# A change to a kernel

A Trainium2 kernel in Tile. Each change is traced through the code before it is run; then its result is given, and at the end why.

## The inputs

From the reference program:

~~~python
D_MODEL = 1024
BATCH = 1
SEQ = 256
DEPTH = 2
GRID_W = 64
CTX_LEN = 256
EPS = 1e-6
F32 = jnp.float32
D_MIX = D_MODEL
N_MIXERS = 4
D_GROUP = D_MIX // N_MIXERS
HY_ORDER = 2
HY_HEADS = 4
HY_SHORT = 3
HY_EMB = 33
HY_BANDS = (HY_EMB - 1) // 2
HY_FFN = 64
HY_TARGET = 1e-2
HY_FAST_PCT = 0.3
HY_SLOW_PCT = 1.5
GM_CHUNK = 128
GM_HEADS = 4
CV_WIDTH = 31
CV_GROUPS = 4
MLA_HEADS = 4
MLA_NOPE = 64
MLA_ROPE = 32
MLA_V = 64
MLA_Q_RANK = 192
MLA_KV_RANK = 128
ROPE_BASE = 10000.0
ATTN_BLOCK = 128
N_EXPERTS = 16
N_EXPERT_GROUPS = 4
EXPERTS_PER_GROUP = N_EXPERTS // N_EXPERT_GROUPS
TOP_K = 2
GROUP_SCORE_TOPK = 2
D_EXPERT = 512
HY_COLS = (HY_ORDER + 1) * D_GROUP
GM_COLS = 2 * D_GROUP
CV_COLS = 2 * D_GROUP
MQ_COLS = MLA_Q_RANK
MKV_COLS = MLA_KV_RANK + MLA_ROPE
HY_OFF = 0
GM_OFF = HY_OFF + HY_COLS
CV_OFF = GM_OFF + GM_COLS
MQ_OFF = CV_OFF + CV_COLS
MKV_OFF = MQ_OFF + MQ_COLS
IN_COLS = MKV_OFF + MKV_COLS
kernel_name = "hybrid_hymba_flow_block"
~~~

The reference program's inputs, by name, type and shape:

~~~text
x: float32 [1, 256, 1024]
c: float32 [1, 1024]
ctx: float32 [1, 256, 1024]
c_ctx: float32 [1024]
ada_w: float32 [2, 1024, 6144]
ada_b: float32 [2, 6144]
norm1_g: float32 [2, 1024]
norm2_g: float32 [2, 1024]
w_in: float32 [2, 1024, 2144]
hy_short_w: float32 [2, 3, 768]
hy_short_b: float32 [2, 768]
hy_f_w1: float32 [2, 33, 64]
hy_f_b1: float32 [2, 64]
hy_f_freq: float32 [2, 64]
hy_f_w2: float32 [2, 64, 64]
hy_f_b2: float32 [2, 64]
hy_f_w3: float32 [2, 64, 1024]
hy_bias: float32 [2, 2, 256]
gm_ln_g: float32 [2, 256]
gm_ln_b: float32 [2, 256]
gm_ws: float32 [2, 4, 128, 128]
gm_bs: float32 [2, 4, 128]
cv_dw_w: float32 [2, 31, 256]
cv_dw_b: float32 [2, 256]
cv_ln_g: float32 [2, 256]
cv_ln_b: float32 [2, 256]
mla_qa_norm: float32 [2, 192]
w_uq: float32 [2, 192, 384]
mla_kva_norm: float32 [2, 128]
w_ukv: float32 [2, 128, 512]
mix_norm_g: float32 [2, 1024]
w_out: float32 [2, 1024, 1024]
w_router: float32 [1024, 16]
router_bias: float32 [16]
exp_w_gate: float32 [2, 16, 1024, 512]
exp_w_up: float32 [2, 16, 1024, 512]
exp_w_down: float32 [2, 16, 512, 1024]
final_norm_g: float32 [1024]
~~~

## The kernel

This version passes the check below. Parts that the changes do not touch are left out, as marked.

~~~python
import math
from contextlib import ExitStack
import numpy as np
import concourse.bass as bass
import concourse.tile as tile
from concourse import mybir
from concourse._compat import with_exitstack
F32 = mybir.dt.float32
F32R = mybir.dt.float32r
I32 = mybir.dt.int32
AF = mybir.ActivationFunctionType
OP = mybir.AluOpType
AX = mybir.AxisListType
ET = mybir.EngineType
PSUM = bass.MemoryType.PSUM
DRAM = bass.MemoryType.DRAM
D = 1024
L = 256
NE = 16
EPS = 1e-6
CH = 2048
RING = 2
ARING = 3
WIDE, WIDER = (3, 4), (4, 0)
BANKS = {"tp": 1, "md": 1, "pj": 2, "sc": 2, "ob": 2}
ORDER = (0, 1, 6, 7, 4, 5, 2, 3)
MANUAL = {ET.PE}
SLOTS = (24, 24)
BLK = 64
QSCALE = 1.0 / math.sqrt(96.0)
TWO_PI_HI = 6.28125
TWO_PI_LO = 2.0 * math.pi - 6.28125
MAGIC = 12582912.0
PI_IN = 3.1415925
T_CONST, T_CONST2 = 9.0, 17.0
T_X = (14.3, 15.8, 22.0, 23.5)
T_ADA = (7.5, 13.0, 20.5, 26.0, 29.0, 32.0, 38.0, 41.0)
def _offsets(parts):
    at, out = 0, {}
    for name, n in parts:
        out[name] = (at, n)
        at += n
    return out, at
CONST, NCONST = _offsets([
# ... lines 45 to 48 left out
NFIRST, NLATE = CONST["df"][0], CONST["di"][0]
FCONST, NFCONST = _offsets([("kx0", 256), ("ki0", 256), ("dec", 512)])
PAR, NPAR = _offsets([
# ... lines 52 to 55 left out
FPAR, NFPAR = _offsets([("fq", 1), ("b1", 1), ("b2", 1), ("w1", 64), ("w2", 64), ("pad", 125), ("zt", 256),
                        ("w3", 1024)])
MISC, NMISC = _offsets([("ct", 256), ("n1g", 16), ("n2g", 16), ("adab", 192), ("wr", 256), ("rb", 16)])
PIECES = [["ckv", "mix", "cq0", "cva0", "cvb0", "hv0", "hx0", "hx1", "cva1", "cvb1", "hx2", "hx3", "gmu0",
# ... lines 60 to 62 left out
RANKS = [(7, 2, 2, 1, 3, 4, 2, 8), (4, 4, 2, 1, 2, 6, 4, 8)]
TURNS = [4 * (p % 4) + 3 - p // 4 for p in range(NE)]
class Loom:
    def __init__(self):
        self.t, self.tasks, self.events, self.spent = 0.0, [], {}, 0.0
    def add(self, gen, rank):
        self.tasks.append([rank, len(self.tasks), gen, self.t, None])
    def fire(self, name, delay=0.0):
        self.events[name] = self.t + self.spent + delay
# ... lines 72 to 100 left out
def hybrid_block_kernel(ctx: ExitStack, tc: tile.TileContext, xin, const, fconst, par, fpar, misc, fng,
                        ada, win, wout, exps, out, dump=None, upto=99):
    nc = tc.nc
    P = 128
    kc = ctx.enter_context(tc.tile_pool(name="kc", bufs=1))
    ring = ctx.enter_context(tc.tile_pool(name="ring", bufs=1))
    psp = ctx.enter_context(tc.tile_pool(name="psp", bufs=1, space=PSUM))
    drp = ctx.enter_context(tc.tile_pool(name="drp", bufs=1, space=DRAM))
    def right(name, bufs=1):
        return tc.tile_pool(name=name, bufs=bufs, side="right")
    def bank(tag="tp"):
        return psp.tile([P, 512], F32, name="b_" + tag, tag=tag, bufs=BANKS[tag])
    class Ring:
        def __init__(self, pool, size, tag=None):
            self.pool, self.size, self.tag, self.users = pool, size, tag, []
        def next(self, n):
            self.users.append(n)
            if self.tag is None:
                return self.pool[(len(self.users) - 1) % self.size]
            return self.pool.tile([P, CH], F32, name="w", tag=self.tag, bufs=self.size)
    class Stream:
        def __init__(self, *rings):
            self.rings = list(rings)
            self.plan, self.held = [], {}
            self.emitted = self.taken = 0
            self.released = {-1}
        def pump(self, most=1 << 30):
            while self.emitted < len(self.plan) and most:
# ... lines 129 to 141 left out
                self.emitted += 1
        def take(self, *spec):
            assert self.plan[self.taken] == spec, (self.plan[self.taken], spec)
            self.taken += 1
            return self.held.pop(self.taken - 1)
        def done(self, n=1, skip=0):
            held = [i for i in range(self.taken) if i not in self.released]
            self.released.update(held[skip:skip + n])
            self.pump()
    def source(kind, l, a):
        if kind == "ada":
            return ada[l * 24 + a]
        if kind == "win":
            return win[l, :, a * CH:min((a + 1) * CH, 17 * D)]
        if kind == "wout":
            return wout[l * 4 + a]
        return exps[l * NE * 6 + a]
    main = Stream(Ring(ring, RING, "w"))
# ... lines 160 to 167 left out
    def mm(out_, lhsT, rhs, **kw):
        n = 1
        for d in rhs.shape[1:]:
            n *= d
        cols = lhsT.shape[1]
        tiles = (4 if cols <= 32 else 2 if cols <= 64 else 1) if "tile_position" in kw else 1
        if lhsT.dtype == F32:
            loom.spent += max(n * 4 / 2400.0, 0.21) / tiles
        else:
            loom.spent += max(n / 2400.0, 0.06)
        nc.tensor.matmul(out_, lhsT=lhsT, rhs=rhs, **kw)
    def transpose(out_, in_, idn):
        loom.spent += 0.215
        nc.tensor.transpose(out_, in_, idn)
    def open_wide(name, size, mods_too=True):
        main.rings.append(Ring(ctx_wide.enter_context(tc.tile_pool(name=name, bufs=size)), size, "w"))
        if mods_too:
            main.rings.append(Ring(ring, ARING, "m"))
        main.pump()
    def close_wide():
        del main.rings[1:]
        ctx_wide.close()
    ctx_wide, late_ctx = ExitStack(), ExitStack()
    cst = kc.tile([P, NCONST], F32, name="cst")
    msc = kc.tile([P, NMISC], F32, name="msc")
    def C(name, a=0, b=None):
        at, n = CONST[name]
        return cst[:, at + a:at + (n if b is None else b)]
    def MS(name, a=0, b=None):
        at, n = MISC[name]
        return msc[:, at + a:at + (n if b is None else b)]
    ident = C("ident")
    ones = C("ones")
    mT = [kc.tile([P, 6, 8, 2], F32, name=f"mT{l}") for l in range(2)]
    half = kc.tile([P, 1], F32, name="half")
    nc.gpsimd.memset(half, -0.5)
    def inv_sqrt(pool, src, n, tag):
        r = pool.tile([P] + list(src.shape[1:]), F32, name=tag)
        nc.vector.tensor_scalar(r, src, 1.0 / n, EPS, op0=OP.mult, op1=OP.add)
        nc.gpsimd.tensor_tensor(r, r, half.to_broadcast(list(r.shape)) if len(r.shape) == 2 else
                                half[:, None, :].to_broadcast(list(r.shape)), op=OP.pow)
        return r
    rr = {"n": 0}
    def copy(dst, src):
        rr["n"] += 1
        if rr["n"] % 2:
            nc.scalar.activation(dst, src, AF.Copy)
        else:
            nc.vector.tensor_copy(dst, src)
    rowp = ctx.enter_context(tc.tile_pool(name="rowp", bufs=2))
    rp = ctx.enter_context(tc.tile_pool(name="rp", bufs=1))
    def mod_cols(l, a):
# ... lines 220 to 227 left out
        r = rowp.tile([P, L], F32, name="rows")
# ... lines 229 to 233 left out
        at = l * 96 + a * 4
        nc.vector.tensor_tensor(mT[l][:, v, 2 * i:2 * i + 2].rearrange("p q c -> p (q c)"), b[:, :4],
                                MS("adab", at, at + 4), op=OP.add)
    def mod_first():
        for a, t in zip(ada_first, T_ADA):
            yield ("at", t)
            yield from mod_cols(0, a)
            loom.fire(f"mod{a}", 0.5)
    def mod_rest():
        yield "h"
        for l, cols in ((0, ada_rest), (1, ada_first + ada_rest)):
            for a in cols:
                yield from mod_cols(l, a)
                yield 4.0
    def bcast(v, h, c):
        b = bank("ob")
        for q in range(4):
            nc.tensor.matmul(b[:, q * P:(q + 1) * P], lhsT=v[:, 4 * h + q, c:c + 1].to_broadcast([P, P]), rhs=ident,
                             start=True, stop=True)
        return b
    hbuf = drp.tile([512, D], F32, name="hbuf")
    ybuf = drp.tile([1024, D], F32, name="ybuf")
    kbuf = drp.tile([P, 5, 512], F32, name="kbuf")
    xres = {}
    fcs = {}
    def spectra(l, slot, KS):
        fs, w3 = fcs[f"fs{l}"], fcs[f"w3{l}"]
        def sine(src, b0):
            a = slot("sna")
            n = a[:64, L:]
            a = a[:64, :L]
            nc.vector.tensor_scalar(a, src, fs[:64, b0:b0 + 1], fs[:64, 0:1], op0=OP.add, op1=OP.mult)
            nc.vector.tensor_scalar(n, a, 1.0 / (2.0 * math.pi), MAGIC, op0=OP.mult, op1=OP.add)
            nc.vector.tensor_scalar(n, n, -MAGIC, None, op0=OP.add)
            nc.vector.scalar_tensor_tensor(a, n, -TWO_PI_HI, a, op0=OP.mult, op1=OP.add)
            nc.vector.scalar_tensor_tensor(a, n, -TWO_PI_LO, a, op0=OP.mult, op1=OP.add)
            nc.vector.tensor_scalar(a, a, PI_IN, -PI_IN, op0=OP.min, op1=OP.max)
            nc.scalar.activation(n, a, AF.Sin)
            return n
# ... lines 273 to 317 left out
        def spectrum(i, mat, src):
            b = bank("sc")
            for tt in range(2):
                mm(b, lhsT=mat(tt), rhs=src[tt].rearrange("p o c -> p (o c)"), start=(tt == 0), stop=(tt == 1))
            nc.vector.tensor_mul(KS[i], b, rn)
# ... lines 323 to 336 left out
    def mix(l):
        T = 4 if l == 0 else 2
        N = T * P
        S = N // L
        with ExitStack() as mctx:
# ... lines 342 to 348 left out
            def slot(name):
                return sl.tile([P, 512], F32, name=name, tag="sl")
            def seg(ap, w=L):
                return ap.rearrange("p (s t) -> p s t", t=w)
            pr = pp.tile([P, NPAR], F32, name="pr")
            def R(name, a=0, b=None):
                at, n = PAR[name]
                return pr[:, at + a:at + (n if b is None else b)]
            KS = [pp.tile([P, 512], F32, name=f"KS{i}") for i in range(5)]
            xs = []
            loom.events.clear()
            if l == 0:
                for t in range(4):
                    xres[t] = xp.tile([P, D], F32, name=f"x{t}")
                fs = [slot("fs") for _ in range(2)]
                w3 = [wp.tile([P, D], F32, name="w3", tag="wh") for _ in range(2)]
                fc = wp.tile([P, D], F32, name="fc", tag="wl")
# ... lines 366 to 390 left out
                def late_loads():
                    yield ("at", 33.0)
                    zero = slot("zero")
                    nc.gpsimd.memset(zero, 0.0)
                    nc.gpsimd.dma_start(ybuf.rearrange("(p r) (a d) -> p (r a) d", p=P, d=512),
                                        zero[:, None, :].to_broadcast([P, 16, 512]))
                    main.pump()
                    nc.sync.dma_start(pr, par[l])
                    nc.sync.dma_start(cst[:, NLATE:], const[:, NLATE:])
# ... lines 400 to 405 left out
            hh = hp.tile([P, 8, 512], F32R, name="hh", tag="hh")
            hl = hp.tile([P, 8, 512], F32R, name="hl", tag="hl")
            def rms(x):
                st = sm.tile([P, 2, 6], F32, name="st2")
                for h in range(2):
                    nc.vector.bn_stats(st[:, h], x[:, h * 512:(h + 1) * 512])
                mv = sm.tile([P, 2], F32, name="mv2")
                nc.vector.bn_aggr(mv, st)
                m = sm.tile([P, 1], F32, name="ms")
                nc.vector.scalar_tensor_tensor(m, mv[:, 0:1], mv[:, 0:1], mv[:, 1:2], op0=OP.mult, op1=OP.add)
                return inv_sqrt(sm, m, 1.0, "r1")
            def norm():
                ss = sm.tile([P, 4, 2], F32, name="ss", bufs=1)
                for t in range(4):
# ... lines 420 to 424 left out
                    else:
                        for h in range(2):
                            nc.scalar.activation(slot("junk"), src[h], AF.Square, accum_out=ss[:, t, h:h + 1])
                        s1 = sm.tile([P, 1], F32, name="s1")
# ... lines 429 to 439 left out
                aT = sm.tile([P, 8, 2], F32, name="aT", bufs=1)
# ... lines 441 to 476 left out
            def split(src, n=D):
                if l == 0:
                    wh = wp.tile([P, D], F32R, name="wh", tag="wh")
                    wl = wp.tile([P, D], F32R, name="wl", tag="wl")
                else:
                    ws = wp.tile([P, 2, D], F32R, name="ws", tag="ws")
                    wh, wl = ws[:, 0], ws[:, 1]
                nc.scalar.activation(wh[:, :n], src, AF.Copy)
                nc.gpsimd.tensor_tensor(wl[:, :n], src, wh[:, :n].bitcast(F32), op=OP.subtract)
                return wh, wl
            def mm3(dst, lhs, rhs, first, last, shared=False):
                for i, (a, b_) in enumerate(((0, 0), (1, 0), (0, 1))):
                    mm(dst, lhsT=lhs[a], rhs=rhs[b_], start=first and i == 0, stop=last and i == 2,
                       skip_group_check=shared)
# ... lines 491 to 509 left out
            def tok_bcast(r, g, width):
                b = bank()
                for t in range(width // P):
                    mm(b[:, t * P:(t + 1) * P], lhsT=r[:, g, t:t + 1].to_broadcast([P, P]), rhs=ident,
                       start=True, stop=True)
                return b
# ... lines 516 to 521 left out
            def into(t_, n):
                def f(b):
                    nc.scalar.activation(t_[:, :n], b[:, :n], AF.Copy)
                return f
            def short(i):
                def f(b):
                    zt = slot("zc")
                    z = seg(zt[:, :N])
                    p = seg(b[:, :N])
                    nc.scalar.activation(z, p, AF.Identity, bias=R("hsb", i, i + 1),
                                         scale=R("hsw", i * 3 + 1, i * 3 + 2))
                    nc.vector.scalar_tensor_tensor(z[:, :, 1:], p[:, :, :L - 1], R("hsw", i * 3, i * 3 + 1),
                                                   z[:, :, 1:], op0=OP.mult, op1=OP.add)
                    nc.vector.scalar_tensor_tensor(z[:, :, :L - 1], p[:, :, 1:], R("hsw", i * 3 + 2, i * 3 + 3),
                                                   z[:, :, :L - 1], op0=OP.mult, op1=OP.add)
                    zc[i] = zt
                return f
            def gate_a(i):
                def f(b):
                    gl = sm.tile([P, S, L + 30], F32, name="gl", bufs=2)
                    nc.gpsimd.memset(gl[:, :, 0:15], 0.0)
                    nc.gpsimd.memset(gl[:, :, L + 15:L + 30], 0.0)
                    nc.scalar.activation(gl[:, :, 15:L + 15], seg(b[:, :N]), AF.Copy)
                    gates[i] = gl
                return f
            def gate_b(i):
                def f(b):
                    sg = slot("sg")
                    nc.scalar.activation(sg[:, :N], b[:, :N], AF.Sigmoid)
                    gl = gates[i]
                    nc.gpsimd.tensor_tensor(gl[:, :, 15:L + 15], gl[:, :, 15:L + 15], seg(sg[:, :N]), op=OP.mult)
                    act_ = slot("cacc")
                    ac = seg(act_[:, :N])
                    nc.vector.tensor_scalar(ac, gl[:, :, 0:L], R("cvw", i * 31, i * 31 + 1), R("cvb", i, i + 1),
                                            op0=OP.mult, op1=OP.add)
                    cacc[i] = act_
                    gates[i] = ac, gl
                    loom.fire(f"gate{i}", 2.0)
                return f
            def taps(i):
                yield f"gate{i}"
                ac, gl = gates[i]
                for j in range(1, 31):
                    nc.vector.scalar_tensor_tensor(ac, gl[:, :, j:j + L], R("cvw", i * 31 + j, i * 31 + j + 1),
                                                   ac, op0=OP.mult, op1=OP.add)
                    if j % 2 == 0:
                        yield 2.0 if l == 0 else 1.2
                loom.fire(f"cvb{i}", 1.0)
            def gelu_u(i):
                def f(b):
                    g = slot("gu")
                    nc.scalar.activation(g[:, :N], b[:, :N], AF.Gelu_apprx_tanh)
                    gu[i] = g
                return f
# ... lines 576 to 623 left out
            def attention():
# ... lines 625 to 660 left out
                def qproj(m, n):
                    b = bank()
                    mm(b[:, :n], lhsT=R("uq", m * P, (m + 1) * P), rhs=cq0[:, :n], start=True, stop=False)
                    mm(b[:, :n], lhsT=R("uq", 512 + m * P, 512 + (m + 1) * P)[:64], rhs=mixs[:64, :n],
                       start=False, stop=True)
                    return b
# ... lines 667 to 683 left out
                def unit(s, h, qt):
# ... lines 685 to 693 left out
                    mx = sm.tile([P, 3], F32, name="mx", bufs=6)
# ... lines 695 to 738 left out
            def hyena():
# ... lines 740 to 742 left out
                for o in range(2):
# ... lines 744 to 754 left out
                    Y = {}
                    def KB(i):
                        return KS[i][:, o * L:(o + 1) * L][:, None, :].to_broadcast([P, S, L])
                    for m in range(2):
                        U = []
# ... lines 760 to 817 left out
            def conv_norm():
                yield "cv0"
                yield "cv1"
                yield from group(2, [cacc[0], cacc[1]])
            def spatial():
                yield "gv1"
                vn = []
                for m in range(T // 2):
                    v2 = slot("vn")
                    nc.scalar.activation(v2, vb[m], AF.Gelu_apprx_tanh)
                    for t in range(2):
                        v = v2[:, t * L:(t + 1) * L]
                        st = sm.tile([P, 6], F32, name="st")
                        nc.vector.bn_stats(st, v)
                        mv = sm.tile([P, 2], F32, name="mv")
# ... lines 833 to 855 left out
            def group(g, ys):
                r = yield from tok_inv([[(y, P, N) for y in ys]], L, "ry")
                b = tok_bcast(r, 0, N)
                for i in range(2):
                    if dump is not None:
                        dump(f"raw{l}_{g}_{i}", ys[i][:, :N])
                    y = slot("y32")
                    nc.vector.scalar_tensor_tensor(y[:, :N], ys[i][:, :N], R("mixg", 2 * g + i, 2 * g + i + 1), b[:, :N],
                                                   op0=OP.mult, op1=OP.mult)
                    ys32[2 * g + i] = y
                yield 1.5
# ... lines 867 to 886 left out
            if l == 0:
                yh = hp.tile([P, 8, 512], F32R, name="yh", tag="hh")
                yl = hp.tile([P, 8, 512], F32R, name="yl", tag="hl")
            else:
                y2 = hp.tile([P, 16, N], F32R, name="y2", tag="hh")
# ... lines 892 to 898 left out
            if l:
                hp2 = ctx_wide.enter_context(tc.tile_pool(name="hx", bufs=1))
                hx = [hp2.tile([P, T, D], F32R, name=n) for n in ("hxh", "hxl")]
                hx.append(hp2.tile([P, T, 4, BLK], F32R, name="ohf"))
                hf2 = hp.tile([P, 2, CH], F32, name="hf2", tag="hl")
                hf = hf2[:, 0].rearrange("p (t d) -> p t d", t=T)
            def spare():
                if l:
                    w2 = hp.tile([P, 2, CH], F32, name="w2", tag="hh")
                    main.rings += [Ring(wp, 2, "ws"), Ring([w2[:, 0], w2[:, 1]], 2)]
                    main.pump()
# ... lines 910 to 915 left out
    def four_onehots(dst, pd, g):
        for t in range(dst.shape[1]):
            nc.vector.tensor_tensor(dst[:, t], C("iota")[:, None, :BLK].to_broadcast([P, 4, BLK]),
                                    pd[:, t].rearrange("p (i r) -> p i r", r=4)[:, :, 3 - g:4 - g].to_broadcast([P, 4, BLK]),
                                    op=OP.is_equal)
    def four_fetch(dst, hx, oh, parts):
        T = oh.shape[1]
        for q in parts:
            b = bank("ob")
            for k in range(2):
                at = (2 * q + k) * P
                for i in range(2 * T):
                    nc.tensor.matmul(b[:, k * 256:(k + 1) * 256], lhsT=hx[i % 2][:, i // 2, at:at + P],
                                     rhs=oh[:, i // 2].rearrange("p i s -> p (i s)"), start=(i == 0), stop=(i == 2 * T - 1))
            copy(dst[q // 2][:, q % 2 * 2:q % 2 * 2 + 2].rearrange("p k i s -> p (k i s)"), b)
    def project(l, T, S, yh, yl, split, mm3, hx, hf, hp, spare):
        N = T * P
        V = nc.vector
        with ExitStack() as pctx:
            sb = pctx.enter_context(right(f"sb{l}"))
            ar = sb.tile([P, 8, 2], F32, name="ar")
# ... lines 937 to 940 left out
            wra = sb.tile([P, S, 8, 32], F32, name="wra")
            sw = sb.tile([P, S, 16], F32, name="sw")
# ... lines 943 to 949 left out
            a2, s2 = [[sb.tile([P, D], F32, name=f"{n}{c}") if l == 0 else xres[2 + i] for c in range(S)]
                      for i, n in enumerate(("a2", "s2"))]
            ssq = sb.tile([P, T, 4], F32, name="ssq")
            lg = bank("md")
            if hf is None:
                hf = sb.tile([P, T, D], F32, name="hf")
            def after(q, bs_, g1):
                qs = slice(q * L, (q + 1) * L)
                for t in range(T):
                    o = sb.tile([P, L], F32, name="o", bufs=2)
                    V.tensor_mul(o, bs_[t // 2][:, (t % 2) * L:(t % 2 + 1) * L], g1[:, t // 2])
                    (nc.gpsimd if t % 2 and q < 3 else V).tensor_tensor(xres[t][:, qs], xres[t][:, qs], o, op=OP.add)
                    nc.scalar.activation(sb.tile([P, L], F32, name="junk"), xres[t][:, qs], AF.Square,
# ... lines 963 to 965 left out
                for j in range(2):
# ... lines 967 to 970 left out
                    hk = sb.tile([P, N], F32, name="hk", tag="hk", bufs=2)
# ... lines 972 to 978 left out
            def rt(name, *shape, pool=sb):
                return pool.tile([P, 4] + list(shape), F32, name=name, tag=name)[:, :T]
            late = None
            for q in range(4):
                w = main.take("wout", l, q)
                bs_ = [bank(("pj", "sc")[q % 2]) for _ in range(T // 2)]
                g1 = sb.tile([P, S, L], F32, name="g1", bufs=2)
# ... lines 986 to 1018 left out
            lgs = sb.tile([P, N], F32, name="lgs", tag="hk", bufs=2)
# ... lines 1020 to 1062 left out
            M = rt("M", 16)
# ... lines 1064 to 1097 left out
            else:
                bf = bank("sc")
                for t in range(T):
                    q = sb.tile([P, BLK], F32, name="oh0", bufs=3)
                    V.tensor_scalar(q, C("iota2", 0, BLK), pd[:, t, TURNS[0]:TURNS[0] + 1], None, op0=OP.is_equal)
# ... lines 1103 to 1109 left out
            if l == 0:
                g = sb.tile([P, 512], F32, name="g0", tag="hk", bufs=2)
                nc.scalar.activation(g, bf, AF.Copy)
            b = bank()
            for t in range(T):
                for k in range(2):
                    q = sb.tile([P, P], F32, name="q1h", tag="q1h", bufs=4)
# ... lines 1117 to 1119 left out
            idx = rp.tile([P, 33], I32, name="idx", tag="idx")
# ... lines 1121 to 1123 left out
            gc = rp.tile([P, 2, 16], F32, name="gc", tag="gc")
# ... lines 1125 to 1127 left out
            if l == 0:
                h0 = rp.tile([P, 8, BLK], F32, name="h0", tag="h0")
# ... lines 1130 to 1138 left out
            cnt = rp.tile([P, 16], I32, name="cnt", tag="cnt")
            V.tensor_copy(cnt, b2[:, :16])
            if dump is not None:
                dump(f"sc{l}", sc.rearrange("p t e -> p (t e)"))
                dump(f"gw{l}", gw.rearrange("p t e -> p (t e)"))
                dump(f"M{l}", Mf)
        return dict(cnt=cnt, idx=idx, gc=gc, pd=pd, pk=pk, rk=rk, hx=hx, h0=h0)
    def to_index(dst, src, n, w, pool):
        e = pool.tile([P, w], F32, name="ixe")
        nc.vector.tensor_scalar(e[:n], src, 0.0, 1e6, op0=OP.is_equal, op1=OP.mult)
        nc.vector.scalar_tensor_tensor(dst, src, -1.0, e[:n], op0=OP.add, op1=OP.add)
    sT = kc.tile([P, 8, 32], F32, name="sT")
    xp = ctx.enter_context(tc.tile_pool(name="xp", bufs=1))
    def moe(l, cnt, idx, gc, pd, pk, rk, hx, h0):
        T = 4 if l == 0 else 2
        N = T * P
        S = N // L
        V = nc.vector
        with ExitStack() as mctx:
            ep = mctx.enter_context(right(f"ep{l}"))
            ew = mctx.enter_context(right(f"ew{l}", 2))
            if l == 0:
                G = [ep.tile([P, D], F32, name=f"G{i}") for i in range(2)]
                Y = [ep.tile([P, D], F32, name=f"Y{i}") for i in range(3)]
                HE = [ep.tile([P, 8, P], F32, name=f"HE{i}") for i in range(2)]
                for g in G + Y:
                    nc.gpsimd.memset(g, 0.0)
            def fill(g, ix):
                nc.gpsimd.indirect_dma_start(out=g, out_offset=None, in_=hbuf[:, :],
                                             in_offset=bass.IndirectOffsetOnAxis(ap=ix, axis=0),
                                             bounds_check=N - 1, oob_is_err=False)
            def count(e):
                return nc.values_load(cnt[0:1, e:e + 1], engines=[ET.Pool], min_val=0, max_val=N)
            def gather(p):
                e = TURNS[p]
                with tc.If(count(e) > BLK) as branch:
                    fill(G[p % 2], idx[:, e:e + 1])
                with branch.Else():
                    fill(G[p % 2][:BLK], idx[:BLK, e:e + 1])
            if l == 0:
                fill(G[1], idx[:, TURNS[1]:TURNS[1] + 1])
                with tc.If(count(TURNS[0]) > BLK):
                    fill(Y[2][BLK:], idx[:BLK, 32:33])
                gather(2)
            if WIDER[l]:
                open_wide(f"wider{l}", WIDER[l], False)
            if l == 0:
                g2 = [ep.tile([P, D], F32, name=f"g2{c}") for c in range(S)]
            else:
                g2f = ep.tile([P, 512], F32, name="g2f")
# ... lines 1189 to 1201 left out
            def onehot(e, cols, off=None):
                qs = []
                for t in range(T):
                    q = ew.tile([P, cols.shape[1]], F32R if l else F32, name=f"oh{t}", tag=f"oh{t}", bufs=1)
                    if off is None:
                        V.tensor_scalar(q, cols, pd[:, t, e:e + 1], None, op0=OP.is_equal)
                    else:
                        V.tensor_scalar(q, cols, off, pd[:, t, e:e + 1], op0=OP.add, op1=OP.is_equal)
                    qs.append(q)
                return qs
            def to_slots(h, b):
                copy(h.rearrange("p k s -> p (k s)"), b)
            def fetch(oh):
                h = rp.tile([P, 8, BLK], F32, name="hO", tag="h0")
                for j in range(4):
                    b = bank("ob")
                    for k in range(2):
                        at = (2 * j + k) * P
                        for i in range(2 * T):
                            nc.tensor.matmul(b[:, k * 256:(k + 1) * 256], lhsT=hx[i % 2][:, i // 2, at:at + P],
                                             rhs=oh[i // 2], start=(i == 0), stop=(i == 2 * T - 1))
                    copy(h[:, 2 * j:2 * j + 2], b.rearrange("p (k s) -> p k s", s=256)[:, :, :BLK])
                return h
            def turn(g, s0, n, tag="hE", part=None, h=None):
                if h is None:
                    h = ew.tile([P, 8, n], F32, name=tag, tag=tag, bufs=2 if tag == "hE" else 1)
# ... lines 1228 to 1237 left out
                return h
            def mm_in(w, h, s0=0, tag="pj"):
                b = bank(tag)
                for k in range(8):
                    for j in range(2):
                        at = (k % 2) * D + j * 512
                        x = h[k // 4][:, k % 4] if isinstance(h, list) else h[:, k, s0:s0 + BLK]
                        nc.tensor.matmul(b[64 * j:64 * j + 64], lhsT=x,
                                         rhs=w[k // 2][:, at:at + 512],
                                         start=(k == 0), stop=(k == 7), tile_position=(0, 64 * j))
                return b
            def act(b, gate, more=""):
                a = AM[bool(more) ^ turn_ % 2] if l else ew.tile([P, 512], F32, name="am", tag="am" + more, bufs=1)
                nc.scalar.activation(a[64:], b[:64], AF.Silu)
                V.scalar_tensor_tensor(a[64:], a[64:], gate[64:], b[64:], op0=OP.mult, op1=OP.mult)
                return a
            def spin(a, more="", aT=None):
                b = bank()
                for f in range(4):
                    nc.tensor.transpose(b[:, f * 64:(f + 1) * 64], a[64:, f * P:(f + 1) * P], ident[64:, 64:])
                if l:
                    aT = AT[turn_ % 2]
                elif aT is None:
                    aT = ew.tile([P, 4, 64], F32, name="aTe", tag="aTe" + more, bufs=1 if more else 2)
                copy(aT.rearrange("p f s -> p (f s)"), b[:, :256])
                return aT
            def mm_out(w, aT, b=None, between=None):
                b = bank("ob") if b is None else b
                for f in range(4):
                    if f == 2 and between:
                        between()
                    for j in range(2):
                        at = (f % 2) * D + j * 512
                        nc.tensor.matmul(b[64 * j:64 * j + 64], lhsT=aT[:, f, :], rhs=w[4 + f // 2][:, at:at + 512],
                                         start=(f == 0), stop=(f == 3), tile_position=(0, 64 * j))
                return b
            def rows(b, y):
                nc.scalar.activation(y[:, :512], b[:64], AF.Copy)
                V.tensor_copy(y[:, 512:], b[64:])
            def scatter(y, ix):
                nc.gpsimd.indirect_dma_start(out=ybuf[:2 * N, :],
                                             out_offset=bass.IndirectOffsetOnAxis(ap=ix, axis=0),
                                             in_=y, in_offset=None, bounds_check=2 * N - 1, oob_is_err=False)
            def spread(oh, tag="ohT"):
                b = bank("md")
                for t in range(T):
                    if l:
                        for j in range(2):
                            nc.tensor.matmul(b[64 * j:64 * j + 64, t * P:(t + 1) * P], lhsT=oh[t][:, :BLK].bitcast(F32),
                                             rhs=ident, start=True, stop=True, tile_position=(0, 64 * j))
                    else:
                        nc.tensor.transpose(b[:, t * P:(t + 1) * P], oh[t], ident)
                o = OT[((tag == "ohT1" and last) + turn_) % 3] if l else ew.tile([P, N], F32R, name=tag, tag=tag, bufs=1)
                nc.scalar.activation(o, b[:, :N], AF.Copy)
                return o
            def scale(oh, tag):
                b = bank("ob")
                for t in range(T):
                    for j in range(2):
                        nc.tensor.matmul(b[64 * j:64 * j + 64], lhsT=oh[t][:, :BLK],
                                         rhs=g2[t // 2][:, j * 512:(j + 1) * 512],
                                         start=(t == 0), stop=(t == T - 1), tile_position=(0, 64 * j))
                u = ew.tile([P, 512], F32, name="u", tag=tag, bufs=1)
                nc.scalar.activation(u, b, AF.Copy)
                return u
            def parts(b, tag="go", u=None):
                yf = u
                if l:
                    yf = ew.tile([P, 512], F32, name="yf", tag="yf", bufs=1)
                V.tensor_mul(yf, b, g2f if l else u)
                st = ST[((tag == "go" and last) + turn_) % 2] if l else ew.tile([P, D], F32R, name="st", tag=tag, bufs=1)
                for h in range(2):
                    a, o = slice(64 * h, 64 * h + 64), slice(64 - 64 * h, 128 - 64 * h)
                    cs = slice(h * 512, (h + 1) * 512)
                    nc.scalar.activation(st[a, cs], yf[a], AF.Copy)
                    V.tensor_tensor(st[o, cs], yf[a], st[a, cs].bitcast(F32), op=OP.subtract)
                return st
            def add(*blocks, only=None):
                for t in range(T) if only is None else only:
                    for h in range(2):
                        cs = slice(h * 512, (h + 1) * 512)
                        b = bank("ob")
                        for i, (st, ohT) in enumerate(blocks):
                            nc.tensor.matmul(b, lhsT=ohT[:, t * P:(t + 1) * P], rhs=st[:, cs],
                                             start=(i == 0), stop=(i == len(blocks) - 1))
                        V.tensor_tensor(xres[t][:, cs], b, xres[t][:, cs], op=OP.add)
            def block(e, w, h, gate, oh, ix, y):
                if local(e):
                    ohT = spread(oh, "ohT1")
                u = scale(oh, "u1") if l == 0 and local(e) else None
                b = mm_out(w, spin(act(mm_in(w, h, tag="md"), gate, "1"), "1"))
                if local(e):
                    add((parts(b, u=u), ohT))
                else:
                    rows(b, y[:BLK])
                    scatter(y[:BLK], ix)
            def overflow(e, w, cv, start, y):
                off = ew.tile([P, 1], F32, name="off", tag="off")
                V.memset(off, float(start))
                def another():
                    cols = C("iota2", 0, P * (1 + l))
                    b = bank()
                    for t in range(T):
                        for k in range(2):
                            q = ew.tile([P, P], F32, name="q1h", tag="q1h")
                            V.tensor_scalar(q, cols[:, :P], off, pk[:, t, k:k + 1], op0=OP.add, op1=OP.is_equal)
                            nc.tensor.matmul(b[:, :3], lhsT=q, rhs=rk[k][:, t, :, e],
                                             start=(t == 0 and k == 0), stop=(t == T - 1 and k == 1))
                    gate = ew.tile([P, 1], F32, name="gate", tag="gate")
                    V.tensor_copy(gate, b[:, 2:3])
                    oh = onehot(e, cols, off) if local(e) else None
                    ix = ew.tile([BLK, 2], I32, name="ixo", tag="ixo")
                    if l:
                        h = fetch(oh)
                    else:
                        to_index(ix, b[:BLK, :2], BLK, 2, ew)
                        nc.gpsimd.memset(y[BLK:], 0.0)
                        fill(y[BLK:], ix[:, 0:1])
                        h = turn(y, BLK, BLK, "hO")
                    block(e, w, h, gate, oh, ix[:, 1:2], y)
                    V.tensor_scalar(off, off, float(BLK), None, op0=OP.add)
                if l == 0:
                    with tc.For_i(start, cv, BLK):
                        another()
                else:
                    another()
                    with tc.If(cv > start + BLK):
                        another()
            if l == 0:
                last_h = HE[0].rearrange("p k s -> p (k s)")
                pairs = [(G[0], Y[0]), (G[1], last_h), (Y[2], Y[0]), (last_h, G[0])]
            def load(t):
                for k, y in enumerate(pairs[t]):
                    nc.sync.dma_start(y, ybuf[k * N + t * P:k * N + (t + 1) * P, :])
            def collect(t):
                y, z = pairs[t]
                nc.gpsimd.tensor_tensor(y, y, z, op=OP.add)
                V.tensor_mul(y, y, g2[t // 2])
                V.tensor_add(xres[t], xres[t], y)
                if t < 2:
                    load(t + 2)
            def local(e):
                return l or e == TURNS[-1]
            def third():
                p3 = ew.tile([P, 4, 2], F32, name="p3", tag="p3", bufs=1)[:, :T]
                V.tensor_scalar(p3, pk, float(-P), None, op0=OP.add)
                b = bank()
                for t in range(T):
                    for k in range(2):
                        q = ew.tile([P, P], F32, name="q1h", tag="q1h")
# ... lines 1388 to 1390 left out
                ix = ep.tile([BLK, 32], I32, name="ix3")
                to_index(ix, b[:BLK, :32], BLK, 32, ew)
                g = ep.tile([P, 16], F32, name="g3")
                V.tensor_copy(g[BLK:], b[:BLK, 32:48])
                return ix, g
            PE_ = {ET.PE}
            engs = [ET.PE, ET.DVE, ET.Activation] + ([] if l else [ET.Pool, ET.SP])
            h = h0
            w = aT = owed = None
            for p, e in enumerate(TURNS if l == 0 else []):
                last = p == NE - 1
                if 0 < p < NE - 2:
                    gather(p + 2)
                cv = nc.values_load(cnt[0:1, e:e + 1], engines=engs, min_val=0, max_val=N)
                pw, w = w, [main.take("exp", l, 6 * e + q) for q in range(6)]
                pT, aT = aT, ew.tile([P, 4, 64], F32, name="aTe", tag="aTe")
                prev = bank("sc") if p else None
                def leave():
                    y, ix = Y[(p - 1) % 3], idx[:, 16 + TURNS[p - 1]:17 + TURNS[p - 1]]
                    rows(prev, y[:BLK])
                    with tc.If(count(TURNS[p - 1]) > BLK) as branch:
                        scatter(y, ix)
                    with branch.Else():
                        scatter(y[:BLK], ix[:BLK])
                if last:
                    with tc.manual_schedule(engines=PE_):
                        mm_out(pw, pT, prev)
                    leave()
                    for t in range(2):
                        load(t)
                    oh = onehot(e, C("iota2", 0, P))
                    u = scale(oh, "u")
                Z = Y[(p + 1) % 3]
                if p == 2:
                    gates()
                with tc.manual_schedule(engines=PE_):
                    b0 = mm_in(w, h)
                    if p == 0:
                        ix3, g3 = third()
                    a0 = act(b0, gc[:, 0, e:e + 1])
                    if last:
                        ohT = spread(oh)
                def before(more=None):
                    got = []
                    def between():
                        spin(a0, aT=aT)
                        if more:
                            got.append(spin(more, "1"))
                    if not last:
                        for j in range(2):
                            turn(G[(p + 1) % 2], 0, P, part=j, h=HE[(p + 1) % 2])
                    if p and not last:
                        mm_out(pw, pT, prev, between)
                    else:
                        between()
                    return got
                with tc.If(count(e) > P):
                    fill(Z[BLK:], ix3[:, e:e + 1])
                with tc.If(cv > BLK) as branch:
                    with tc.manual_schedule(engines={ET.PE, ET.DVE} if last else PE_):
                        h, s0 = (h, BLK) if p else (turn(Y[2], BLK, BLK, "hO"), 0)
                        b1 = mm_in(w, h, s0, "md")
                        a1 = act(b1, gc[:, 1, e:e + 1], "1")
                        if last:
                            oh1 = onehot(e, C("iota2", P, 2 * P))
                            ohT1 = spread(oh1, "ohT1")
                        aT1, = before(a1)
                        if last:
                            u1 = scale(oh1, "u1")
                        if last:
                            first = mm_out(w, aT, bank("sc"))
                        b1 = mm_out(w, aT1)
                        if last:
                            for t in range(T):
                                collect(t)
                    if last:
                        add((parts(first, "st", u), ohT), (parts(b1, u=u1), ohT1))
                    else:
                        for j in range(2):
                            nc.scalar.activation(Y[p % 3][BLK:, j * 512:(j + 1) * 512], b1[64 * j:64 * j + 64], AF.Copy)
                    with tc.If(cv > P):
                        if last:
                            cols = ew.tile([P, P], F32, name="cols", tag="cols", bufs=1)
                            V.tensor_scalar(cols, C("iota2", 0, P), float(P), None, op0=OP.add)
                        block(e, w, turn(Z, BLK, BLK, "hO"), g3[:, e:e + 1], onehot(e, cols) if last else None,
                              ix3[:, 16 + e:17 + e], Z)
                        with tc.If(cv > P + BLK):
                            overflow(e, w, cv, P + BLK, Z)
                with branch.Else():
                    with tc.manual_schedule(engines=PE_):
                        before()
                        if last:
                            first = mm_out(w, aT, bank("sc"))
                    if last:
                        for t in range(T):
                            collect(t)
                        add((parts(first, "st", u), ohT))
                main.done(4 if p == 0 else 8 if last else 6)
                if p and not last:
                    leave()
                h = HE[(p + 1) % 2]
            if l:
                four = [[[hx[2][:, :4], hx[2][:, 4:]], hx[3]], [[xres[t].rearrange("p (k i s) -> p k i s", k=4, i=4) for t in (2, 3)],
                                 ep.tile([P, T, 4, BLK], F32R, name="ohs")]]
                off1 = ep.tile([P, 1], F32, name="off1")
                V.memset(off1, float(BLK))
                at = CONST["cosq"][0]
                AM = [cst[:, at + 512 * i:at + 512 * (i + 1)] for i in range(2)]
                AT = [rowp.tile([P, 4, 64], F32, name="rows") for _ in range(2)]
                OT = [ew.tile([P, N], F32R, name=f"ohT{i}", bufs=1) for i in range(3)]
                ST = [ew.tile([P, D], F32R, name=f"st{i}", bufs=1) for i in range(2)]
                def begin(p):
                    w = [main.take("exp", l, 6 * TURNS[p] + q) for q in range(6)]
                    return w, mm_in(w, [x[:, :, p % 4] for x in four[p // 4 % 2][0]])
                with tc.manual_schedule(engines=PE_):
                    w, b0 = begin(0)
            for p, e in enumerate(TURNS if l else []):
                last, turn_ = p == NE - 1, p
                cv = nc.values_load(cnt[0:1, e:e + 1], engines=engs, min_val=0, max_val=N)
                now, nxt = four[p // 4 % 2], four[(p // 4 + 1) % 2]
                pT = aT
                def rest(first=None):
                    with tc.If(cv > BLK) as branch:
                        oh1 = onehot(e, C("iota2"), off1)
                        ohT1 = spread(oh1, "ohT1")
                        b = mm_out(w, spin(act(mm_in(w, fetch(oh1)), gc[:, 1, e:e + 1], "1"), "1"))
                        if first is not None:
                            add((parts(first, "st"), was), (parts(b), ohT1))
                        else:
                            add((parts(b), ohT1))
                        with tc.If(cv > P):
                            overflow(e, w, cv, P, None)
                    if first is not None:
                        with branch.Else():
                            add((parts(first, "st"), was))
                with tc.manual_schedule(engines=PE_ if last else {ET.PE, ET.DVE, ET.Activation}):
                    if not last:
                        rest()
                        main.done(4, 2 if p else 0)
                    a0 = act(b0, gc[:, 0, e:e + 1])
                if p % 4 == 0 and p < NE - 4:
                    four_onehots(nxt[1], pd, p // 4 + 1)
                with tc.manual_schedule(engines=PE_):
                    if owed:
                        add(owed, only=[0])
                    if p:
                        prev = mm_out(pw, pT, bank("sc"))
                        main.done(2)
                        now_owed = parts(prev, "st"), before
                    if p < NE - 4:
                        four_fetch(nxt[0], hx, nxt[1], [p % 4])
                    aT = spin(a0)
                    was = spread([now[1][:, t, p % 4] for t in range(T)])
                    if owed:
                        add(owed, only=[1])
                    if p == 0:
                        gates()
                    owed = now_owed if p else None
                    if last:
                        add(owed)
                        first = mm_out(w, aT, bank("sc"))
                    else:
                        pw = w
                        w, b0 = begin(p + 1)
                before = was
                if last:
                    rest(first)
                    main.done(6)
            if dump is not None:
                for t in range(T):
                    dump(f"x{l}_{t}", xres[t])
# ... lines 1562 to 1575 left out
    with tc.tile_pool(name="fin", bufs=2) as fp:
        fg = fp.tile([P, D], F32, name="fg", bufs=1)
        nc.scalar.dma_start(fg, bass.AP(tensor=fng.tensor, offset=fng.offset, ap=[[0, P], [1, D]]))
        ss = fp.tile([P, 2], F32, name="ssf", bufs=1)
        for t in range(2):
            o = fp.tile([P, D], F32, name="of")
# ... lines 1582 to 1585 left out
def _constants():
    c = np.zeros((128, NCONST), np.float32)
    fc = np.zeros((128, NFCONST), np.float32)
    def put(name, a):
        a = np.asarray(a)
        dst, (at, n) = (c, CONST[name]) if name in CONST else (fc, FCONST[name])
        dst[:a.shape[0], at:at + n] = a.reshape(a.shape[0], -1)
    p = np.arange(128)
    put("ident", np.eye(128))
# ... lines 1595 to 1622 left out
    put("cosq", np.tile(cq, (4, 1)))
    put("sinq", np.tile(sq, (4, 1)))
# ... lines 1625 to 1636 left out
    put("iota", np.tile(np.arange(128), (128, 1)))
    put("iota2", np.tile(np.arange(128) % 64, (128, 2)) + 64 * (np.arange(256) >= 128))
# ... lines 1639 to 1642 left out
    put("wg", np.tile(4 - np.arange(4), (128, 1)))
    put("low", np.tile(np.tril(np.ones((4, 4)), -1).reshape(1, 16), (128, 1)))
    return c, fc, zt
def _pack(i):
# ... lines 1647 to 1652 left out
    for l in range(2):
        def put(name, v):
            at, n = PAR[name]
            par[l, :v.shape[0], at:at + n] = v.reshape(v.shape[0], -1)
        def cols(v):
            return v.reshape(-1, 128).T
        put("hsw", f["hy_short_w"][l].reshape(3, 6, 128).transpose(2, 1, 0))
# ... lines 1660 to 1665 left out
        at = PAR["qa"][0]
# ... lines 1667 to 1672 left out
        put("glg", np.tile(f["gm_ln_g"][l], (128, 1)))
        put("glb", np.tile(f["gm_ln_b"][l], (128, 1)))
# ... lines 1675 to 1678 left out
        at = PAR["uq"][0]
# ... lines 1680 to 1697 left out
    def putm(name, v):
        at, n = MISC[name]
        misc[:, at:at + n] = v.reshape(128, -1)
    putm("ct", ct)
    putm("wr", wr)
    putm("rb", np.tile(f["router_bias"], (128, 1)))
# ... lines 1704 to 1712 left out
    at = {"cq0": 1792, "cva0": 1280, "cva1": 1408, "cvb0": 1536, "cvb1": 1664, "hv0": 512, "hv1": 640,
          "hx0": 0, "hx1": 128, "hx2": 256, "hx3": 384, "gmu0": 768, "gmu1": 896, "ckv": 1984}
# ... lines 1715 to 1724 left out
    for n, at in (("exp_w_gate", 0), ("exp_w_up", 512)):
# ... lines 1726 to 1730 left out
_INS = ["xin", "const", "fconst", "par", "fpar", "misc", "fng", "ada", "win", "wout", "exps"]
def kernel(**inputs):
# ... lines 1733 to 1739 left out
    for name in _INS:
        v = packed[name]
        arrays[f"in_{name}_dram"] = v
        args.append(nc.dram_tensor(f"in_{name}_dram", v.shape, _mybir.dt.from_np(v.dtype), kind="ExternalInput").ap())
    args.append(nc.dram_tensor("out_0_dram", (1, L, D), F32, kind="ExternalOutput").ap())
# ... lines 1745 to 1749 left out
~~~

## The check

Each version is built for the chip and then run in the instruction-level simulator with its race detector on. The run must end, and the outputs must be finite and agree with the reference within bounds. A version can fail by a data race, a semaphore race, a deadlock, NaN or inf, wrong values, a read of memory that it has not written, or a refusal by the build. The simulator fills memory that was never written with NaN and refuses most reads of bytes that still belong to an earlier tile. Tile gives a tile its slot at its first write; tiles of one tag take their slots in the order in which the code first writes them, while other ready work may be reordered; a deadlock over slots is found when the kernel is built.

## Change 1, to the kernel above

~~~diff
--- before.py
+++ after.py
@@ -1394,7 +1394,7 @@
                 V.tensor_copy(g[BLK:], b[:BLK, 32:48])
                 return ix, g
             PE_ = {ET.PE}
-            engs = [ET.PE, ET.DVE, ET.Activation] + ([] if l else [ET.Pool, ET.SP])
+            engs = [ET.PE, ET.DVE, ET.Activation, ET.Pool, ET.SP]
             h = h0
             w = aT = owed = None
             for p, e in enumerate(TURNS if l == 0 else []):
@@ -1499,21 +1499,18 @@
                 AT = [rowp.tile([P, 4, 64], F32, name="rows") for _ in range(2)]
                 OT = [ew.tile([P, N], F32R, name=f"ohT{i}", bufs=1) for i in range(3)]
                 ST = [ew.tile([P, D], F32R, name=f"st{i}", bufs=1) for i in range(2)]
-                def begin(p):
-                    w = [main.take("exp", l, 6 * TURNS[p] + q) for q in range(6)]
-                    return w, mm_in(w, [x[:, :, p % 4] for x in four[p // 4 % 2][0]])
-                with tc.manual_schedule(engines=PE_):
-                    w, b0 = begin(0)
+                oh1 = onehot(TURNS[0], C("iota2"), off1)
             for p, e in enumerate(TURNS if l else []):
                 last, turn_ = p == NE - 1, p
                 cv = nc.values_load(cnt[0:1, e:e + 1], engines=engs, min_val=0, max_val=N)
                 now, nxt = four[p // 4 % 2], four[(p // 4 + 1) % 2]
-                pT = aT
+                pw, pT, w = w, aT, [main.take("exp", l, 6 * e + q) for q in range(6)]
                 def rest(first=None):
                     with tc.If(cv > BLK) as branch:
-                        oh1 = onehot(e, C("iota2"), off1)
-                        ohT1 = spread(oh1, "ohT1")
-                        b = mm_out(w, spin(act(mm_in(w, fetch(oh1)), gc[:, 1, e:e + 1], "1"), "1"))
+                        with tc.manual_schedule(engines=PE_):
+                            a1 = act(mm_in(w, fetch(oh1)), gc[:, 1, e:e + 1], "1")
+                            ohT1 = spread(oh1, "ohT1")
+                            b = mm_out(w, spin(a1, "1"))
                         if first is not None:
                             add((parts(first, "st"), was), (parts(b), ohT1))
                         else:
@@ -1523,14 +1520,17 @@
                     if first is not None:
                         with branch.Else():
                             add((parts(first, "st"), was))
-                with tc.manual_schedule(engines=PE_ if last else {ET.PE, ET.DVE, ET.Activation}):
-                    if not last:
-                        rest()
-                        main.done(4, 2 if p else 0)
-                    a0 = act(b0, gc[:, 0, e:e + 1])
+                if not last:
+                    rest()
                 if p % 4 == 0 and p < NE - 4:
                     four_onehots(nxt[1], pd, p // 4 + 1)
                 with tc.manual_schedule(engines=PE_):
+                    b0 = mm_in(w, [x[:, :, p % 4] for x in now[0]])
+                    if not last:
+                        main.done(4, 2 if p else 0)
+                    a0 = act(b0, gc[:, 0, e:e + 1])
+                    if not last:
+                        oh1 = onehot(TURNS[p + 1], C("iota2"), off1)
                     if owed:
                         add(owed, only=[0])
                     if p:
@@ -1549,9 +1549,6 @@
                     if last:
                         add(owed)
                         first = mm_out(w, aT, bank("sc"))
-                    else:
-                        pw = w
-                        w, b0 = begin(p + 1)
                 before = was
                 if last:
                     rest(first)
~~~

### Trace

1. The hunks in order.
 - `engs` now also names `ET.Pool` and `ET.SP` in layer 1.
 - `begin` and its pre-loop call go. `oh1 = onehot(TURNS[0], C("iota2"), off1)` comes before the loop (`ew` tags `oh0`, `oh1`, one slot each).
 - The top of each turn now sets `pw, pT, w` and takes six chunks.
 - `rest` reads the outer `oh1`. Its PE part sits in a `manual_schedule(engines=PE_)` and runs fetch, `mm_in`, `act`, `spread`, `spin`, `mm_out` (banks `ob`, `pj`, `md`, `tp`, `ob`).
 - `rest()` for turns 0..14 moves out of the three-engine manual schedule. `mm_in` of the turn, `done(4, ...)`, `a0` and the next `oh1` move into the PE manual block.
 - The trailing `pw = w` and `begin(p + 1)` go.

2. Engines of `cv`. `nc.values_load(cnt[0:1, e:e + 1], engines=engs, ...)` now loads on five engines. Layer 0 uses exactly that list for sixteen turns, so the operand is legal. Could SP, in order, hold a weight load behind an If that needs that load? A matmul inside the If depends on the chunk's DMA, which is traced before `take` returns it, so Tile has to place the DMA ahead. A load that waits for a chunk's release waits on PE work of earlier code. No cycle appears.

3. Names. Old `rest` assigned `oh1` locally. New `rest` has no assignment to it, so it reads `moe`'s variable, set before the loop. Turn 0: `TURNS[0]` = 3, and `e` = 3. Turn 0 then sets `oh1` for `TURNS[1]` after `rest()`. Turn 7 sets that of turn 8. Turn 14 sets that of `TURNS[15]`; turn 15 sets none, and `rest(first)` reads it at the end. Every read has the matching expert. `off1` gets `V.memset(off1, float(BLK))` before the first use, and the 256 columns equal those of the former call.

4. `w` and `pw`. At turn 0 `w` is None from `w = aT = owed = None`, so `pw` is None, and `mm_out(pw, ...)` stands under `if p:`. Turn 1: `pw` is expert 3's chunk list. Turn 15: `pw` is turn 14's, as the removed else branch gave.

5. Chunk releases. Turn 0: taken 6, held 0..5; `done(4, 0)` after `mm_in` releases 0..3, which serve `w[k // 2]`, k<8. Turn 1: taken 12, held 4..11; `done(4, 2)` releases 6..9. Its `mm_in` comes before that line and `rest()` before both. Then `mm_out(pw, ...)` reads 4 and 5, and `done(2)` releases them. Turn 15: no `done(4)`, `done(2)` frees turn 14's tail, `done(6)` the rest. Is a chunk taken that was never emitted? Between the old `begin(p + 1)` and the new `take` stands no `done`, so the emitted count is the same. `pump` and `run` are partly unseen.

6. Inputs of `mm_in`. `now[0]` is `four[p // 4 % 2][0]`, the old index. Turn 3 writes part 3 of `four[1]`; turn 4 reads `four[1]` and only afterwards overwrites `four[0]`, whose last reader is turn 3's `mm_in`, earlier in the code. Tile's history orders that write after the read.

7. Fixed buffers. `AM[bool(more) ^ turn_ % 2]`: turn 4's `rest` takes AM[1], `a0` takes AM[0]. `AT[turn_ % 2]`: `rest` writes AT[0] while `pT` is AT[1], which `mm_out(pw, pT, ...)` still needs; no clobber. `OT`: turn 4's `rest` writes OT[1], `before` is OT[0], the owed block's is OT[2]; `was` later reuses OT[1] after `rest`'s `add`. `ST`: `rest` writes ST[0], the owed one is ST[1]. Turn 15: `first` goes to ST[1], `parts(b)` to ST[0]; `ohT1` is OT[1], `was` OT[0].

8. PSUM. Tags give 1+1+2+2+2 = 8 banks, and the Trainium skill gives eight per partition. Can fixed PE order wedge? In `rest`: four `ob` fetches, each drained by `copy`; then `pj`, drained by `act`; `md`, drained by ACT; `tp`, drained by `copy`; `ob` for `mm_out`, drained by `parts`. In the turn: `pj`, then `ob`, `sc`, `ob`, `tp`, `md`, `ob`. Every drain needs only PE work already issued. `b0` is no longer live across `rest`, so `pj` is lighter than before. Accumulation groups each start with `start` set on their first matmul, on their own bank or partition half.

9. Slots of `oh0` and `oh1`. First writes in code: `oh1` of the turn outside the If, `overflow`'s `onehot` inside `If(cv > P)`, then the next turn's `oh1` after the If. `overflow` needs the single slot while the first tile was allocated outside. Its readers, `fetch(oh1)` and `spread(oh1, "ohT1")`, both precede that nested If, inside the same outer If. So no accessor of the older tile follows the request. Does the release land inside the If, or only after it? If only after it, the build would find a slot deadlock. The printed lines do not show this; the dependencies themselves hold no cycle. This stays the main doubt.

10. The next `oh1` waits for both the old readers and `overflow`'s readers; all are earlier in the code. No later reader of the old tile exists, since `was` reads `now[1]`, not these tiles. Size is 256 columns as before, so no space grows.

11. `g2f` is read by `parts` in turn 0's `rest`, ahead of `gates()`. That relative order is untouched by the diff, and the lines that fill `g2f` are left out; nothing rests on it.

12. Weighing. Values, chunk accounting, buffers and banks all close. The riskiest new access is the read of the hoisted `oh1` in `rest`, closed by `oh1 = onehot(TURNS[p + 1], C("iota2"), off1)` with turn 15 excluded. The residual risk is a slot deadlock at build from the tag shared with `overflow`. A pass is forecast.

Verdict before the run: it passes the check (chance of passing: 69 in 100).

### Result

The version deadlocked.

~~~text
DeadlockException: Deadlock detected!
Tile oh0_11629 (needed by I-11611, BassTileConditionalBlock from kernel.py::1518) is waiting for a slot of tag 'oh0' (without tag= or offset=, a tile's tag is its name) of pool 'ew1' (bufs=1); all of that tag's slots are held by oh0_11490.
If the tiles on a line above must be live at the same time, raise bufs= for their tag or give some of them another tag.
  line 1742, in kernel: with _tile.TileContext(nc) as tc:
~~~

## Trying a fix

Step 9 found it: the If at line 1518, `with tc.If(cv > P):`, wants oh0_11629 for `overflow` while the hoisted oh0_11490 holds the only `oh0` slot of `ew1`. A repair must spare that request; rewriting the already read `oh1` adds no space.

~~~diff
--- before.py
+++ after.py
@@ -1200,8 +1200,8 @@
                                          start=True, stop=True, tile_position=(0, 64 * h))
                 V.tensor_copy(g2f, b)
-            def onehot(e, cols, off=None):
+            def onehot(e, cols, off=None, into=None):
                 qs = []
                 for t in range(T):
-                    q = ew.tile([P, cols.shape[1]], F32R if l else F32, name=f"oh{t}", tag=f"oh{t}", bufs=1)
+                    q = into[t] if into else ew.tile([P, cols.shape[1]], F32R if l else F32, name=f"oh{t}", tag=f"oh{t}", bufs=1)
                     if off is None:
                         V.tensor_scalar(q, cols, pd[:, t, e:e + 1], None, op0=OP.is_equal)
@@ -1346,5 +1346,5 @@
                     gate = ew.tile([P, 1], F32, name="gate", tag="gate")
                     V.tensor_copy(gate, b[:, 2:3])
-                    oh = onehot(e, cols, off) if local(e) else None
+                    oh = onehot(e, cols, off, oh1 if l else None) if local(e) else None
                     ix = ew.tile([BLK, 2], I32, name="ixo", tag="ixo")
                     if l:
~~~

In layer 1 `overflow` now asks for no `oh0` or `oh1` slot, in its first or second `another()`. It overwrites 256-column tiles whose readers `fetch` and `spread` come earlier, and the next turn's tiles wait for its readers. Space and layer 0 are unchanged. The remaining risk is a second slot or ordering deadlock around the moved If, hidden so far by this one; the printed bank order shows none. Chance of passing: 77 in 100.

The patched version passed the check.

The run confirms that with `into` set to `oh1` the build finds an order, and the run's race detector and values pass; the patched version was not run on a chip. The patch cures the fault and keeps the hoist. It gives up separate `overflow` one-hots: both calls of `another()` rewrite the hoisted tiles, and so must wait for their readers, as the single slot would also have required. The request did not have to be spared: as the message says, a larger `bufs=` or another tag for some of the tiles is the other way, at the price of space. Other data was not tried.

## Why change 1 failed

The deciding rule comes from Tile's behaviour, and the message bears it out: a tile's slot comes free at its release, not at its last read, and an If is ordered as one unit. A tile first written outside an If and still used inside it is released only after the whole If. Before the change, `oh1 = onehot(e, C("iota2"), off1)` stood inside `with tc.If(cv > BLK) as branch:`, so its release could precede the nested If.

On a chip. The build stops while the instructions are being ordered, so no program exists and nothing reaches a chip.

The trace in hindsight. Step 9 reached the right place and asked the right question, then left it open with "The printed lines do not show this" and gave a pass. "So no accessor of the older tile follows the request" was taken as enough, though the release frees the slot, not the last read.

Step 9's "the dependencies themselves hold no cycle" is false once the release is counted. Step 10's "all are earlier in the code" serves the next hoisted `oh1`, written after the If, but does not cover `overflow`'s request inside it. The patched version keeps that later order and removes only the nested request.

Step 6 is loose: at turn 4 `four_onehots(nxt[1], pd, p // 4 + 1)` writes the one-hot half of `four[0]` before that turn's `mm_in`. The last reader of that half is turn 3's `was = spread(...)`, so the write stays ordered. Step 8's "on their own bank or partition half" is also not true of `fetch` and `four_fetch`: there two groups share one bank by column halves. The first group is complete before the second starts, and a start clears the written-bits but not the data, as the Trainium skill's page on PSUM says, so the values hold. The runs showed no second fault.

To carry over. When a change hoists a tile's first write out of an If while its readers stay inside, check whether anything inside that If asks for a slot of the same tag. The outer tile is not released until the If ends, so with bufs=1 such a request can never be met.
